# SBUF layout of the transposed memory operand: block 0 of the high and low copies moved into tensors of its own, with producers and readers re-indexed

A Trainium2 kernel in raw Bass, reviewed for correctness before it was run.

## The reference

~~~python
import math
import jax, jax.numpy as jnp
from jax import lax
import numpy as np
D_MODEL = 1024
BATCH = 1
SEQ = 256
DEPTH = 2
N_MEM = 256
XA_HEADS = 4
XA_HEAD_DIM = D_MODEL // XA_HEADS
POOL_WINDOWS = (2, 4, 8, 16)
POOL_GROUP_DIM = D_MODEL // 8
POOL_WIDTH = len(POOL_WINDOWS) * POOL_GROUP_DIM
SSM_HEAD_DIM = 64
SSM_INNER = D_MODEL
SSM_HEADS = SSM_INNER // SSM_HEAD_DIM
SSM_GROUPS = 2
SSM_STATE = 128
SSM_CONV = 4
SSM_CHUNK = 128
SSM_GN = SSM_GROUPS * SSM_STATE
SSM_CONV_DIM = SSM_INNER + 2 * SSM_GN
AB_IN = POOL_WIDTH + SSM_INNER + SSM_CONV_DIM + SSM_HEADS
AB_OUT = POOL_WIDTH + SSM_INNER
CONF_DIM = D_MODEL
CONF_KERNEL = 31
SC_DIM = D_MODEL
SC_KERNEL = 3
CD_IN = 2 * CONF_DIM + 3 * SC_DIM
CD_OUT = CONF_DIM + SC_DIM
MLP_HIDDEN = 4 * D_MODEL
N_EVEN = (DEPTH + 1) // 2
N_ODD = DEPTH // 2
RMS_EPS = 1e-6
LN_EPS = 1e-5
kernel_name = 'hybrid_pool_ssd_conformer_shortconv'
def rmsnorm(x, g):
    xf = x.astype(jnp.float32)
    y = xf * lax.rsqrt(jnp.mean(xf * xf, axis=-1, keepdims=True) + RMS_EPS)
    return (y * g.astype(jnp.float32)).astype(x.dtype)
def causal_dwconv(u, w):
    width, ch = w.shape
    return lax.conv_general_dilated(
        u, w.astype(u.dtype)[:, None, :], window_strides=(1,),
        padding=[(width - 1, 0)], dimension_numbers=('NWC', 'WIO', 'NWC'),
        feature_group_count=ch)
def pool_mixer(u, pool_w, pool_scale):
    S = u.shape[1]
    count = jnp.arange(1, S + 1, dtype=jnp.float32)[None, :, None]
    outs = []
    for g, w in enumerate(POOL_WINDOWS):
        ug = u[..., g * POOL_GROUP_DIM:(g + 1) * POOL_GROUP_DIM]
        cs = jnp.cumsum(ug.astype(jnp.float32), axis=1)
        cs_prev = jnp.pad(cs, ((0, 0), (w, 0), (0, 0)))[:, :S]
        mean = (cs - cs_prev) / jnp.minimum(count, float(w))
        outs.append((mean.astype(u.dtype) - ug) @ pool_w[g])
    return jnp.concatenate(outs, axis=-1) * pool_scale
def ssd_chunked(xh, dt, a, bm, cm):
    Bsz, S, H, P = xh.shape
    G, N = bm.shape[2], bm.shape[3]
    R = H // G
    nc = S // SSM_CHUNK
    L = SSM_CHUNK
    x = xh.reshape(Bsz, nc, L, G, R, P).astype(jnp.float32)
    dtc = dt.reshape(Bsz, nc, L, G, R)
    b = bm.reshape(Bsz, nc, L, G, N).astype(jnp.float32)
    c = cm.reshape(Bsz, nc, L, G, N).astype(jnp.float32)
    dA = dtc * a.reshape(G, R)
    cs = jnp.moveaxis(jnp.cumsum(dA, axis=2), 2, -1)
    xdt = x * dtc[..., None]
    causal = jnp.tril(jnp.ones((L, L), dtype=bool))
    diff = cs[..., :, None] - cs[..., None, :]
    decay = jnp.exp(jnp.where(causal, diff, -jnp.inf))
    cb = jnp.einsum('bclgn,bcsgn->bcgls', c, b)
    y_diag = jnp.einsum('bcgls,bcgrls,bcsgrp->bclgrp', cb, decay, xdt)
    decay_to_end = jnp.exp(cs[..., -1:] - cs)
    states = jnp.einsum('bclgn,bcgrl,bclgrp->bcgrpn', b, decay_to_end, xdt)
    chunk_decay = jnp.exp(cs[..., -1])
    def step(h, inp):
        st, dec = inp
        return dec[..., None, None] * h + st, h
    h0 = jnp.zeros((Bsz, G, R, P, N), jnp.float32)
    _, prev = lax.scan(step, h0, (jnp.moveaxis(states, 1, 0), jnp.moveaxis(chunk_decay, 1, 0)))
    prev = jnp.moveaxis(prev, 0, 1)
    y_off = jnp.einsum('bclgn,bcgrpn,bcgrl->bclgrp', c, prev, jnp.exp(cs))
    return (y_diag + y_off).reshape(Bsz, S, H, P)
def mixer_ab(h, w_in, pool_w, pool_scale, conv_w, conv_b, dt_bias, a_log, d_skip, norm_w, w_out):
    Bsz, S, _ = h.shape
    u = h @ w_in
    o1 = POOL_WIDTH
    o2 = o1 + SSM_INNER
    o3 = o2 + SSM_CONV_DIM
    pool_u, z, xbc, dt_raw = u[..., :o1], u[..., o1:o2], u[..., o2:o3], u[..., o3:]
    pool_out = pool_mixer(pool_u, pool_w, pool_scale)
    xbc = jax.nn.silu(causal_dwconv(xbc, conv_w) + conv_b)
    xs = xbc[..., :SSM_INNER]
    bm = xbc[..., SSM_INNER:SSM_INNER + SSM_GN].reshape(Bsz, S, SSM_GROUPS, SSM_STATE)
    cm = xbc[..., SSM_INNER + SSM_GN:].reshape(Bsz, S, SSM_GROUPS, SSM_STATE)
    dt = jax.nn.softplus((dt_raw + dt_bias).astype(jnp.float32))
    a = -jnp.exp(a_log.astype(jnp.float32))
    xh = xs.reshape(Bsz, S, SSM_HEADS, SSM_HEAD_DIM)
    y = ssd_chunked(xh, dt, a, bm, cm)
    y = y + d_skip.astype(jnp.float32)[:, None] * xh.astype(jnp.float32)
    gsz = SSM_INNER // SSM_GROUPS
    y = y.reshape(Bsz, S, SSM_GROUPS, gsz) * jax.nn.silu(z.astype(jnp.float32)).reshape(Bsz, S, SSM_GROUPS, gsz)
    y = y * lax.rsqrt(jnp.mean(y * y, axis=-1, keepdims=True) + RMS_EPS)
    y = y.reshape(Bsz, S, SSM_INNER) * norm_w.astype(jnp.float32)
    mix = jnp.concatenate([pool_out, y.astype(h.dtype)], axis=-1)
    return mix @ w_out
def mixer_cd(h, w_in, dw_w, dw_b, ln_g, ln_b, sc_w, w_out):
    u = h @ w_in
    v = u[..., :CONF_DIM] * jax.nn.sigmoid(u[..., CONF_DIM:2 * CONF_DIM])
    v = causal_dwconv(v, dw_w) + dw_b
    vf = v.astype(jnp.float32)
    mu = jnp.mean(vf, axis=-1, keepdims=True)
    var = jnp.mean(jnp.square(vf - mu), axis=-1, keepdims=True)
    vn = (vf - mu) * lax.rsqrt(var + LN_EPS) * ln_g.astype(jnp.float32) + ln_b.astype(jnp.float32)
    conf_out = jax.nn.silu(vn).astype(h.dtype)
    off = 2 * CONF_DIM
    bg = u[..., off:off + SC_DIM]
    cg = u[..., off + SC_DIM:off + 2 * SC_DIM]
    hh = u[..., off + 2 * SC_DIM:]
    sc_out = bg * causal_dwconv(cg * hh, sc_w)
    return jnp.concatenate([conf_out, sc_out], axis=-1) @ w_out
def cross_attn(h, mem, wq, wkv, wo):
    Bsz, S, D = h.shape
    M = mem.shape[1]
    q = (h @ wq).reshape(Bsz, S, XA_HEADS, XA_HEAD_DIM)
    kv = mem @ wkv
    k = kv[..., :D].reshape(Bsz, M, XA_HEADS, XA_HEAD_DIM)
    v = kv[..., D:].reshape(Bsz, M, XA_HEADS, XA_HEAD_DIM)
    s = jnp.einsum('bshd,bmhd->bhsm', q, k).astype(jnp.float32) / math.sqrt(XA_HEAD_DIM)
    p = jax.nn.softmax(s, axis=-1).astype(h.dtype)
    o = jnp.einsum('bhsm,bmhd->bshd', p, v).reshape(Bsz, S, D)
    return o @ wo
def sq_relu_mlp(h, w1, w2):
    r = jax.nn.relu(h @ w1)
    return (r * r) @ w2
def setup_inputs(seed: int = 0) -> dict:
    key = jax.random.key(seed)
    ks = jax.random.split(key, 26)
    f32 = jnp.float32
    def nrm(k, shape, scale):
        return scale * jax.random.normal(k, shape, f32)
    dt0 = jnp.exp(jax.random.uniform(ks[14], (N_EVEN, SSM_HEADS), f32, math.log(1e-3), math.log(1e-1)))
    return {
        'x': nrm(ks[0], (BATCH, SEQ, D_MODEL), 1.0),
        'mem': nrm(ks[1], (BATCH, N_MEM, D_MODEL), 1.0),
        'norm_gains': 1.0 + nrm(ks[2], (DEPTH, 6, D_MODEL), 0.05),
        'xa_wq': nrm(ks[3], (DEPTH, D_MODEL, D_MODEL), D_MODEL ** -0.5),
        'xa_wkv': nrm(ks[4], (DEPTH, D_MODEL, 2 * D_MODEL), D_MODEL ** -0.5),
        'xa_wo': nrm(ks[5], (DEPTH, D_MODEL, D_MODEL), D_MODEL ** -0.5),
        'mlp_w1': nrm(ks[6], (DEPTH, D_MODEL, MLP_HIDDEN), D_MODEL ** -0.5),
        'mlp_w2': nrm(ks[7], (DEPTH, MLP_HIDDEN, D_MODEL), MLP_HIDDEN ** -0.5),
        'ab_w_in': nrm(ks[8], (N_EVEN, D_MODEL, AB_IN), D_MODEL ** -0.5),
        'pool_w': nrm(ks[9], (N_EVEN, len(POOL_WINDOWS), POOL_GROUP_DIM, POOL_GROUP_DIM), POOL_GROUP_DIM ** -0.5),
        'pool_scale': 1.0 + nrm(ks[10], (N_EVEN, POOL_WIDTH), 0.1),
        'ssm_conv_w': nrm(ks[11], (N_EVEN, SSM_CONV, SSM_CONV_DIM), SSM_CONV ** -0.5),
        'ssm_conv_b': nrm(ks[12], (N_EVEN, SSM_CONV_DIM), 0.02),
        'ssm_dt_bias': dt0 + jnp.log(-jnp.expm1(-dt0)),
        'ssm_a_log': jnp.log(jax.random.uniform(ks[15], (N_EVEN, SSM_HEADS), f32, 1.0, 16.0)),
        'ssm_d': 1.0 + nrm(ks[16], (N_EVEN, SSM_HEADS), 0.1),
        'ssm_norm': 1.0 + nrm(ks[17], (N_EVEN, SSM_INNER), 0.05),
        'ab_w_out': nrm(ks[18], (N_EVEN, AB_OUT, D_MODEL), AB_OUT ** -0.5),
        'cd_w_in': nrm(ks[19], (N_ODD, D_MODEL, CD_IN), D_MODEL ** -0.5),
        'conf_dw_w': nrm(ks[20], (N_ODD, CONF_KERNEL, CONF_DIM), CONF_KERNEL ** -0.5),
        'conf_dw_b': nrm(ks[21], (N_ODD, CONF_DIM), 0.02),
        'conf_ln_g': 1.0 + nrm(ks[22], (N_ODD, CONF_DIM), 0.05),
        'conf_ln_b': nrm(ks[23], (N_ODD, CONF_DIM), 0.02),
        'sc_conv_w': nrm(ks[24], (N_ODD, SC_KERNEL, SC_DIM), SC_KERNEL ** -0.5),
        'cd_w_out': nrm(ks[25], (N_ODD, CD_OUT, D_MODEL), CD_OUT ** -0.5),
    }
def reference(x, mem, norm_gains, xa_wq, xa_wkv, xa_wo, mlp_w1, mlp_w2,
              ab_w_in, pool_w, pool_scale, ssm_conv_w, ssm_conv_b, ssm_dt_bias,
              ssm_a_log, ssm_d, ssm_norm, ab_w_out,
              cd_w_in, conf_dw_w, conf_dw_b, conf_ln_g, conf_ln_b, sc_conv_w, cd_w_out):
    for layer in range(DEPTH):
        g = norm_gains[layer]
        i = layer // 2
        h = rmsnorm(x, g[0])
        if layer % 2 == 0:
            m = mixer_ab(h, ab_w_in[i], pool_w[i], pool_scale[i], ssm_conv_w[i], ssm_conv_b[i],
                         ssm_dt_bias[i], ssm_a_log[i], ssm_d[i], ssm_norm[i], ab_w_out[i])
        else:
            m = mixer_cd(h, cd_w_in[i], conf_dw_w[i], conf_dw_b[i], conf_ln_g[i], conf_ln_b[i],
                         sc_conv_w[i], cd_w_out[i])
        x = x + rmsnorm(m, g[1])
        h = rmsnorm(x, g[2])
        x = x + rmsnorm(cross_attn(h, mem, xa_wq[layer], xa_wkv[layer], xa_wo[layer]), g[3])
        h = rmsnorm(x, g[4])
        x = x + rmsnorm(sq_relu_mlp(h, mlp_w1[layer], mlp_w2[layer]), g[5])
    return x
_drawn_inputs = setup_inputs
def setup_inputs(seed=0):
    import zlib
    import numpy as np
    out = dict(_drawn_inputs(seed))
    spreads = {}
    factors = {'ssm_conv_b': 3.001, 'conf_dw_b': 5.06, 'conf_ln_g': 3.861, 'conf_ln_b': 25.696}
    for name, (base, spread) in spreads.items():
        noise = np.random.default_rng([zlib.crc32(name.encode()), seed]).standard_normal(out[name].shape)
        drawn = base * np.exp(spread * noise) if base else spread * noise
        out[name] = __import__('jax').numpy.asarray(drawn.astype(out[name].dtype))
    for name, factor in factors.items():
        out[name] = (out[name] * factor).astype(out[name].dtype)
    return out
~~~

## The kernel before

This version passed the check below.

Parts that the change does not touch are left out, as marked.

~~~python
from contextlib import ExitStack
import numpy as np
import concourse.bass as bass
from concourse import mybir
F32 = mybir.dt.float32
F32R = mybir.dt.float32r
ALU = mybir.AluOpType
ACT = mybir.ActivationFunctionType
AX = mybir.AxisListType
P = 128
SLOTS = 6
WARM = (7, 3)
POOL_WINDOWS = (2, 4, 8, 16)
RMS_EPS, LN_EPS = 1e-6, 1e-5
class Ledger:
    def __init__(self, known):
        self.count, self.at, self.known = {}, {}, known
    def tick(self, sem, *label):
        self.count[sem] = self.count.get(sem, 0) + 1
        if label:
            assert (sem, *label) not in self.at, label
            self.at[(sem, *label)] = self.count[sem]
# ... lines 23 to 75 left out
LATE_HI = (1, 2, 2, 3, 4, 5, 5, 7)
LATE_LO = (1, 1, 2, 2, 3, 4, 5, 5)
# ... lines 78 to 173 left out
def trunk(nc, A, out, known):
    T = A["x"].shape[1]
    D = A["x"].shape[2]
    J = D // P
    HEADS = A["ssm_a_log"].shape[1]
    TT = T // P
    H2 = T * 2
    XA_SCALE = 1.0 / 16.0
    L = Ledger(known)
# ... lines 183 to 191 left out
    NU = len(units)
    pool_lo = [False] * NU
    for u in range(first[("gate", 1)], first[("out", 1, "late", 0, 0)]):
        pool_lo[u] = u % 8 != 7
    lo_count, nd, npl = [], 0, 0
    for u in range(NU):
        nd, npl = nd + (not pool_lo[u]), npl + pool_lo[u]
        lo_count.append(npl if pool_lo[u] else nd)
    use, by_use, uses = {}, {}, [0] * 8
    for label, b in bank_plan():
        assert label not in use, label
        use[label] = (b, uses[b])
        by_use[b, uses[b]] = label
        uses[b] += 1
    ctx = ExitStack()
    with ctx:
        def sb(name, shape, dt=F32, scope=ctx):
            return scope.enter_context(nc.sbuf_tensor(name, [P, *shape], dt))
        def sem(name):
            return ctx.enter_context(nc.semaphore(name))
        def skip(nbytes, scope=ctx):
            scope.enter_context(nc.sbuf_tensor(f"skip{len(skips)}", [P, nbytes // 4], F32))
            skips.append(nbytes)
        skips = []
        w_hi = sb("w_hi", [SLOTS, 2, 512], F32R)
        with ExitStack() as s:
            raw = sb("raw", [SLOTS, 2, 512], scope=s)
        w_lo = sb("w_lo", [SLOTS, 2, 512], F32R)
        xT = sb("xT", [J, T])
        skip(256)
        mem_hi, mem_lo = sb("mem_hi", [J, T], F32R), sb("mem_lo", [J, T], F32R)
        skip(192)
        h_hi, h_lo = sb("h_hi", [J, T], F32R), sb("h_lo", [J, T], F32R)
        with ExitStack() as s:
            quad_w = sb("quad_w", [64, 32], scope=s)
        k_hi, k_lo = sb("k_hi", [J, T], F32R), sb("k_lo", [J, T], F32R)
        ident, ones, tri, cbmask = sb("ident", [P]), sb("ones", [P]), sb("tri", [P]), sb("cbmask", [3 * P])
        Rrow, Nrow = sb("Rrow", [T]), sb("Nrow", [T])
        vecs = sb("vecs", [512])
        sq = sb("sq", [2, H2])
        Ssum, S2 = sb("Ssum", [H2]), sb("S2", [T])
        stat = sb("stat", [16, 8])
        rfac = sb("rfac", [16, 8])
        mhalf = sb("mhalf", [8])
        ssq = sb("ssq", [6, 4])
        skip(2240)
        with ExitStack() as s:
            v_hi, v_lo = sb("v_hi", [TT, D], F32R, s), sb("v_lo", [TT, D], F32R, s)
        with ExitStack() as s:
            my_hi, my_lo = sb("my_hi", [J, T], F32R, s), sb("my_lo", [J, T], F32R, s)
            hold = s.pop_all()
        ctx.enter_context(hold)
        with ExitStack() as s:
            xtok, memtok = sb("xtok", [TT, D], scope=s), sb("memtok", [TT, D], scope=s)
            stage = sb("stage", [2, P], scope=s)
        with ExitStack() as s:
            xdt = sb("xdt", [TT, D], scope=s)
            mp_hi, mp_lo = sb("mp_hi", [4, T], F32R, s), sb("mp_lo", [4, T], F32R, s)
            E = sb("E", [4, 3 * P], scope=s)
# ... lines 251 to 267 left out
        with ExitStack() as s:
# ... lines 269 to 276 left out
            Rsq = sb("Rsq", [T], scope=s)
            sct = sb("sct", [2, H2], scope=s)
        with ExitStack() as s:
            skip(64, s)
# ... lines 281 to 285 left out
        with ExitStack() as s:
            r_hi, r_lo = sb("r_hi", [2, 4, T], F32R, s), sb("r_lo", [2, 4, T], F32R, s)
            relu, rsq = sb("relu", [2, H2], scope=s), sb("rsq", [2, H2], scope=s)
            otok = sb("otok", [TT, D], scope=s)
            mg = sb("mg", [TT, D], scope=s)
# ... lines 291 to 294 left out
        ps = ctx.enter_context(nc.psum_tensor("ps", [P, 8, 512], F32))
# ... lines 296 to 305 left out
        GAIN, MISC, DW = 0, 128, 256
        dw = A["conf_dw_w"][0]
        KW = dw.shape[0]
        DVE_BLOCKS = J - 2
        QUAD = 4
        STEPS = (KW + QUAD - 1) // QUAD
        CQ = P // QUAD
        DW_COPIES = DVE_BLOCKS + 1 + STEPS
        SHW = T + QUAD * (STEPS - 1)
        QT = DW + P + 64
# ... lines 316 to 318 left out
        MISC_ROWS = [("convw", A["ssm_conv_w"].rearrange("a k (j p) -> (a k j) p", p=P)),
# ... lines 320 to 326 left out
        misc_at, n = {}, 0
        for name, v in MISC_ROWS:
            misc_at[name] = MISC + n
            n += v.shape[0]
        MISC_N = n
        def vec(name, j):
            return vecs[:, misc_at[name] + j:misc_at[name] + j + 1]
        def tap(k, j):
            at = DW + j * KW + k
            return vecs[:, at:at + 1]
        def shifted(b):
            return shift[:, b, 0:QUAD * SHW].rearrange("p (g x) -> p g x", g=QUAD)
        def bank(label):
            return ps[:, use[label][0], :]
        def bank2(label):
            return ps[:, use[label][0], :].rearrange("p (c t) -> p c t", c=2)
        def full(label):
            return pe_made, after("pe", label)
        def freed(engine, label):
            L.at[("free", label)] = (engine, now(engine))
        def row2(r):
            return r[:, :].unsqueeze(1).broadcast_to([P, 2, T])
        def lo_wait(u):
            return (lo_ready_pool if pool_lo[u] else lo_ready_dve), lo_count[u]
        def mixer_out(l, kt):
            if l == 0:
                return (mp_hi[:, kt, :], mp_lo[:, kt, :]) if kt < 4 else (my_hi[:, kt - 4, :], my_lo[:, kt - 4, :])
            return mh[:, kt, :], ml[:, kt, :]
        FILL = {(0, 0): ("V", 0, 0), (0, 1): ("V", 1, 0), (0, 2): ("V", 1, 1), (1, 0): ("K", 1, 1)}
        def fill_dst(seg, q):
            if seg[0] == "V":
                c = slice(512 * seg[2], 512 * seg[2] + 512)
                return v_hi[:, q, c], v_lo[:, q, c]
            c = slice(4 * seg[2] + 2 * q, 4 * seg[2] + 2 * q + 2)
            return k_hi[:, c, :], k_lo[:, c, :]
        def fill_name(seg, q):
            return seg + (q,) if seg[0] == "V" else ("K", seg[1], 2 * seg[2] + q)
        block = ctx.enter_context(nc.Block())
        @block.sync
        def _(sp_):
            def x_half(g):
                c = slice(512 * g, 512 * g + 512)
                sp_.dma_start(xtok[:, :, c], A["x"][0][:, c].rearrange("(t p) d -> p t d", p=P))\
                    .then_inc(x_landed[g], 16)
            x_half(0)
            def later_inputs():
                for name, v in MISC_ROWS:
                    r0 = misc_at[name] - MISC
                    sp_.dma_start(stage[r0:r0 + v.shape[0], 1, :], v).then_inc(vec_landed, 16)
# ... lines 376 to 402 left out
            def mem_inputs():
                sp_.dma_start(poolw[:, :, :], A["pool_w"][0].rearrange("g i o -> i g o")).then_inc(poolw_landed, 16)
                sp_.dma_start(memtok[:, :, :], A["mem"][0].rearrange("(t p) d -> p t d", p=P)).then_inc(mem_landed, 16)
            for u in range(NU):
                if u == 4:
# ... lines 408 to 435 left out
        def _(pe):
# ... lines 437 to 637 left out
            for k in range(J // 4):
                for g in range(4):
                    mm = nc.tensor.matmul(ps[32 * g:32 * g + 32, use[("dt",)][0], 0:T], wdtg[:, 4 * k + g, :],
                                          xT[:, 4 * k + g, :], start=(k == 0), stop=(k == J // 4 - 1),
                                          skip_group_check=True)
# ... lines 643 to 647 left out
            for t in range(TT):
                mm = nc.tensor.matmul(bank(("dtT",))[:, t * HEADS:(t + 1) * HEADS], dtT[:, t * P:(t + 1) * P],
                                      vecs[:, ID32:ID32 + HEADS], start=True, stop=True)
            mm.then_inc(*finish(("dtT",)))
            pe.wait_ge(mem_landed, 16)
            for i in range(4):
                transposes(("memT", i), [((c * TT + t) * P, memtok[:, t, (2 * i + c) * P:(2 * i + c + 1) * P], P)
                                         for c in range(2) for t in range(TT)])
            project(("xbc", 2), [("xbc", 2, 0), ("xbc", 2, 1)], h_src)
            project(("z", 0), [("z", 0, 0), ("z", 0, 1)], h_src)
            pe.wait_ge(pool_made, after("pool", "dA"))
            acquire(("cs",))
            dt_ = sp[:, 8, :].rearrange("p (t h) -> p t h", t=TT)
            dA = sp[:, 9, :].rearrange("p (t h) -> p t h", t=TT)
            for t in range(TT):
                nc.tensor.matmul(bank(("cs",))[:, t * HEADS:(t + 1) * HEADS], tri[:, :], dA[:, t, :],
                                 start=True, stop=True)
            nc.tensor.matmul(bank(("cs",))[:, 2 * HEADS:3 * HEADS], ones[:, :], dA[:, 0, :],
                             start=True, stop=True).then_inc(*finish(("cs",)))
            pe.wait_ge(act_made, after("act", "xc", 3))
            for i in range(4):
                t, q = i // 2, i % 2
                transposes(("xsT", i), [(c * P, xc[:, 4 * q + c, t * P:(t + 1) * P], P) for c in range(4)])
            project(("z", 1), [("z", 1, 0), ("z", 1, 1)], h_src)
            pe.wait_ge(act_made, after("act", "xc", 5))
            for g in range(2):
                acquire(("cb", g))
                nc.tensor.matmul(bank(("cb", g))[:, 0:T], xc[:, 8 + g, 0:P], xc[:, 10 + g, :], start=True, stop=True)
                nc.tensor.matmul(bank(("cb", g))[:, T:T + P], xc[:, 8 + g, P:T], xc[:, 10 + g, P:T],
                                 start=True, stop=True).then_inc(*finish(("cb", g)))
            def mem_src(kt):
                return mem_hi[:, kt, :], mem_lo[:, kt, :]
            def y_pair(i):
                for h in (2 * i, 2 * i + 1):
                    yb = ("y", h // 4)
                    if h % 4 == 0:
                        acquire(yb)
                    pe.wait_ge(dve_made, after("dve", "EC", h))
                    dst = ps[64 * (h % 2):64 * (h % 2) + 64, use[yb][0], :].rearrange("p (c t) -> p c t", c=2)
                    nc.tensor.matmul(dst[:, i % 2, :], xdt[:, 0, h * 64:(h + 1) * 64], E[:, h % 4, 0:T],
                                     start=True, stop=False, skip_group_check=True)
                    mm = nc.tensor.matmul(dst[:, i % 2, P:T], xdt[:, 1, h * 64:(h + 1) * 64], E[:, h % 4, T:T + P],
                                          start=False, stop=True, skip_group_check=True)
                    if h % 4 == 3:
                        mm.then_inc(*finish(yb))
                        L.also("pe", "head", h)
                    else:
                        mm.then_inc(pe_made, tick("pe", "head", h))
            def row_pair(i):
                acquire(("rows", i))
                for hh in range(2):
                    for t in range(TT):
                        mm = nc.tensor.matmul(bank(("rows", i))[:, hh * T + t * P:hh * T + (t + 1) * P],
                                              dA[:, t, 2 * i + hh:2 * i + hh + 1].broadcast_to([P, P]), tri[:, :],
                                              start=True, stop=True)
                mm.then_inc(*finish(("rows", i)))
# ... lines 704 to 707 left out
            project(("pool", 0), pool_banks, h_src, only=[2, 3])
            pe.wait_ge(dve_made, after("dve", "mem", 3))
            for i in range(8):
                g = i // 4
                project(("K", 0, g), [("K", 0, g, 0), ("K", 0, g, 1)], mem_src, only=[i % 4], tail=1)
                if i + 2 < 8:
                    row_pair(i + 2)
# ... lines 715 to 717 left out
                if i == 5:
                    pe.wait_ge(poolw_landed, 16)
                    for n in range(2):
                        acquire(("pooled", n))
                        for c in range(2):
                            pe.wait_ge(pool_made, after("pool", "pdiff", 2 * n + c))
                            mm = nc.tensor.matmul(bank2(("pooled", n))[:, c, :], poolw[:, 2 * n + c, :],
                                                  pdiff[:, 2 * n + c, :], start=True, stop=True)
                        mm.then_inc(*finish(("pooled", n)))
# ... lines 727 to 744 left out
            def halves_turned(l, n):
                parts = [(c, i) for i in range(4) for c in range(2)]
                def turn(t, i, c):
                    src = mt[:, t, (2 * i + c) * P:(2 * i + c + 1) * P]
                    return nc.tensor.transpose(bank(("mT", l, n, i))[:, (c * TT + t) * P:(c * TT + t + 1) * P], src,
                                               ident[:, :])
                for i in range(4):
# ... lines 752 to 754 left out
                for c, i in parts:
                    turn(0, i, c)
                for c, i in parts:
                    if c == 0:
                        if i < 2:
                            pe.wait_ge(act_made, after("act", "mt", l, n, 1, i))
                        else:
                            pe.wait_ge(dve_made, after("dve", "mt", l, n, 1, i))
                    mm = turn(1, i, c)
                    if c == 1:
                        mm.then_inc(*finish(("mT", l, n, i)))
            def v_group(l, g, only):
                seg = ("V", l, g)
                for ui in only:
                    u = first[seg] + ui
                    pe.wait_ge(*lo_wait(u))
                    for i in range(2):
                        kt = 2 * ui + i
                        for t in range(TT):
                            if kt == 0:
                                acquire(seg + (t,))
                            ms = slice(t * P, (t + 1) * P)
                            wh, wl = w_hi[:, u % SLOTS, i, :], w_lo[:, u % SLOTS, i, :]
                            dst = bank(seg + (t,))
                            nc.tensor.matmul(dst, mem_hi[:, kt, ms], wh, start=(kt == 0), stop=False)
                            nc.tensor.matmul(dst, mem_hi[:, kt, ms], wl, start=False, stop=False)
                            mm = nc.tensor.matmul(dst, mem_lo[:, kt, ms], wh, start=False, stop=(kt == J - 1))
                            if kt == J - 1:
                                mm.then_inc(*finish(seg + (t,)))
                    if ui == 3:
                        L.also("pe", "unit", u)
                    else:
                        mm.then_inc(pe_made, tick("pe", "unit", u))
            def scores(l, h):
                acquire(("scores", l, h))
                pe.wait_ge(dve_made, after("dve", "q", l, h))
                pe.wait_ge(dve_made, after("dve", "K", l, h))
                for t in range(TT):
                    for c in range(2):
                        j = 2 * h + c
                        mm = three(bank2(("scores", l, h))[:, t, :],
                                   (q_hi[:, j, t * P:(t + 1) * P], q_lo[:, j, t * P:(t + 1) * P]),
                                   (k_hi[:, j, :], k_lo[:, j, :]), t == 0 and c == 0, c == 1)
                mm.then_inc(*finish(("scores", l, h)))
            def prob_T(l, h):
                pe.wait_ge(dve_made, after("dve", "prob", l, h))
                transposes(("pT", l, h), [((m * TT + t) * P, prob[:, h, t, m * P:(m + 1) * P], P)
                                          for m in range(TT) for t in range(TT)])
            def attend(l, h):
                acquire(("o", l, h))
                pe.wait_ge(dve_made, after("dve", "pT", l, h))
                pe.wait_ge(dve_made, after("dve", "V", l, h // 2, 1))
                for c in range(2):
                    for m in range(TT):
                        col = slice(h * T + c * P, h * T + (c + 1) * P)
                        mm = three(bank2(("o", l, h))[:, c, :], (v_hi[:, m, col], v_lo[:, m, col]),
                                   (pt_hi[:, h, m, :], pt_lo[:, h, m, :]), c == 0 and m == 0, m == 1)
                mm.then_inc(*finish(("o", l, h)))
            for l in range(2):
                if l == 1:
                    for n, name in enumerate([("gate", 0), ("a", 0), ("gate", 1), ("a", 1), ("cg", 0), ("hh", 0),
# ... lines 816 to 825 left out
                        else:
                            project(name, dest, h_src, ready=h_ready("in1") if n == 0 else None, tail=2 if n else 0)
                    project(("K", 1, 0, "early"), [("K", 1, 0, 0), ("K", 1, 0, 1)], mem_src, last_k=False)
                ke, kl = ((0, 4), (8, 0))[l]
                if l == 0:
                    tokens(("out", 0, "early", 0), out_banks(0, 0), mix0, k0=ke, last_k=False,
                            ready=mix_ready(0))
                    pe.wait_ge(dve_made, after("dve", "Sg", 1))
                    token_sums(("gstat",), halves(Sg[:, 0, :]) + halves(Sg[:, 1, :]))
                    tokens(("out", 0, "early", 1), out_banks(0, 1), mix0, k0=ke, last_k=False, only=[0])
                    pe.wait_ge(pool_made, after("pool", "gr"))
                    rows(("grow",), [rfac[:, 8, i:i + 1] for i in range(4)])
                    tokens(("out", 0, "early", 1), out_banks(0, 1), mix0, k0=ke, last_k=False, only=[1])
                else:
                    acquire(("conv7",))
# ... lines 841 to 943 left out
        def _(act):
# ... lines 945 to 965 left out
            for j in range(J):
                if j % 2 == 0:
                    round_to(j // 2)
                    act.wait_ge(*full(("xT", j // 2)))
                nc.scalar.activation(h_hi[:, j, :], bank2(("xT", j // 2))[:, j % 2, :], ACT.Identity,
                                     scale=gain(0, 0, j)).then_inc(act_made, tick("act", "h", "in0", j))
            for i in range(4):
                act.wait_ge(dve_made, after("dve", "h", "in0", 2 * i + 1))
                nc.scalar.activation(xT[:, 2 * i:2 * i + 2, :], bank2(("xT", i)), ACT.Copy)\
                    .then_inc(act_made, tick("act", "xTc", i))
                freed("act", ("xT", i))
# ... lines 977 to 985 left out
            act.wait_ge(*full(("R0",)))
            nc.scalar.activation(Rrow[:, :], bank(("R0",))[:, 0:T], ACT.Copy).then_inc(act_made, tick("act", "Rrow", 0))
            freed("act", ("R0",))
            act.wait_ge(ssm_landed, 16 * 4)
# ... lines 990 to 996 left out
                        .then_inc(act_made, tick("act", *(("tap0", i) if c else ())))
            def silu_pair(i):
                act.wait_ge(dve_made, after("dve", "conv", i))
                nc.scalar.activation(xc[:, 2 * i:2 * i + 2, :], xc[:, 2 * i:2 * i + 2, :], ACT.Silu)\
                    .then_inc(act_made, tick("act", "xc", i))
            F_ = first
            act.wait_ge(*full(("vecs",)))
            nc.scalar.activation(vecs[:, MISC:MISC + MISC_N], bank(("vecs",))[:, MISC:MISC + MISC_N], ACT.Copy)\
                .then_inc(act_made, tick("act", "vecs"))
            freed("act", ("vecs",))
            own()
            first_taps(0)
            first_taps(1)
            act.wait_ge(*full(("dt",)))
            nc.scalar.activation(dtT[:, :], bank(("dt",))[:, 0:T], ACT.Copy)\
                .then_inc(act_made, tick("act", "dtT"))
            freed("act", ("dt",))
            round_to(F_[("xbc", 1)] + 4)
            for i in range(2):
                silu_pair(i)
                round_to(F_[("xbc", 1)] + i + 5)
            round_to(F_[("xbc", 2)] + 3)
            for i in range(4):
                act.wait_ge(*full(("memT", i)))
                nc.scalar.activation(mem_hi[:, 2 * i:2 * i + 2, :], bank2(("memT", i)), ACT.Copy)\
                    .then_inc(act_made, tick("act", "mem", i))
            first_taps(2)
            first_taps(3)
            round_to(F_[("z", 0)])
            act.wait_ge(pool_made, after("pool", "spabs"))
            nc.scalar.activation(sp[:, 2, :], sp[:, 1, :], ACT.Exp, scale=-1.0).then_inc(act_made, tick("act", "spexp"))
            round_to(F_[("z", 0)] + 2)
            act.wait_ge(pool_made, after("pool", "sp1"))
            nc.scalar.activation(sp[:, 4, :], sp[:, 3, :], ACT.Ln).then_inc(act_made, tick("act", "spln"))
            silu_pair(2)
            round_to(F_[("z", 0)] + 3)
            silu_pair(3)
            first_taps(4)
            first_taps(5)
            round_to(F_[("z", 1)] + 1)
            act.wait_ge(*full(("cs",)))
            nc.scalar.activation(cs[:, 0:3, :], bank(("cs",))[:, 0:3 * HEADS].rearrange("p (a h) -> p a h", a=3), ACT.Copy)\
                .then_inc(act_made, tick("act", "cs"))
            freed("act", ("cs",))
            for i in range(4, 6):
                silu_pair(i)
                round_to(F_[("z", 1)] + i - 2)
            for i in range(4):
                act.wait_ge(dve_made, after("dve", "z", i))
# ... lines 1046 to 1048 left out
            def hi_of(dst, label, *name, wait=None):
                act.wait_ge(*full(label))
                if wait:
                    act.wait_ge(*wait)
                nc.scalar.activation(dst, bank2(label) if len(dst.shape) == 3 else bank(label), ACT.Copy)\
                    .then_inc(act_made, tick("act", *name))
            def y_squares(i):
# ... lines 1056 to 1060 left out
            def decay_exp(i):
                act.wait_ge(dve_made, after("dve", "cs"))
                act.wait_ge(dve_made, after("dve", "E", 2 * i + 1))
                for h in (2 * i, 2 * i + 1):
                    nc.scalar.activation(E[:, h % 4, P:2 * P], bank2(("rows", i))[:, h % 2, P:T], ACT.Exp,
                                         bias=cs[:, 3, h:h + 1]).then_inc(act_made, tick("act"))
                freed("act", ("rows", i))
# ... lines 1068 to 1094 left out
            act.wait_ge(*full(("grow",)))
            nc.scalar.activation(Rg[:, :, :], bank2(("grow",)), ACT.Copy).then_inc(act_made, tick("act", "Rg"))
            freed("act", ("grow",))
            for c in range(J):
                act.wait_ge(dve_made, after("dve", "yn", c))
                nc.scalar.activation(my_hi[:, c, :], zs[:, c, :], ACT.Copy).then_inc(act_made, tick("act", "mix", 0, 4 + c))
                round_to(F_[("out", 0, "late", 0, 0)] + LATE_HI[c])
            def attention(l):
                W = F_[("wo", l, "early", 0)]
# ... lines 1104 to 1165 left out
            for l in range(2):
                m_out = [("out", l, g, q) for g in range(2) for q in range(2)]
                if l == 1:
# ... lines 1169 to 1239 left out
                    for c in range(J):
# ... lines 1241 to 1243 left out
                        own()
                        nc.scalar.activation(mh[:, c, :], cv[:, c, :], ACT.Copy).then_inc(act_made, tick("act", "mix", 1, c))
                        round_to(F_[("out", 1, "late", 0, 0)] + LATE_HI[c])
                    for q in range(2):
# ... lines 1248 to 1322 left out
        def _(dve):
            V = nc.vector
            nu = [0]
            def low_to(u):
                while nu[0] <= min(u, NU - 1):
                    v = nu[0]
                    if not pool_lo[v]:
                        dve.wait_ge(hi_ready, v + 1)
                        V.tensor_tensor(w_lo[:, v % SLOTS, :, :], raw[:, v % SLOTS, :, :], f(w_hi[:, v % SLOTS, :, :]),
                                        ALU.subtract).then_inc(lo_ready_dve, 1)
                    nu[0] += 1
            def own():
                dve.wait_ge(dve_made, now("dve"))
            F_ = first
            def low_h(tag, l, s, j):
                dve.wait_ge(act_made, after("act", "h", tag, j))
                V.scalar_tensor_tensor(out=h_lo[:, j, :], in0=xT[:, j, :], scalar=gain(l, s, j), in1=f(h_hi[:, j, :]),
                                       op0=ALU.mult, op1=ALU.subtract).then_inc(dve_made, tick("dve", "h", tag, j))
            V.memset(mhalf[:, :], -0.5).then_inc(dve_made, tick("dve", "mhalf"))
            V.memset(upad[:, :, :, 0:3], 0.0).then_inc(dve_made, tick("dve"))
            V.memset(wdtg[:, :, :], 0.0).then_inc(dve_made, tick("dve"))
            V.memset(pu[:, :, 0:16], 0.0).then_inc(dve_made, tick("dve", "pads"))
            for j in range(J):
                if j % 2 == 0:
                    low_to(j // 2)
                dve.wait_ge(act_made, after("act", "h", "in0", j | 1))
                V.scalar_tensor_tensor(out=h_lo[:, j, :], in0=bank2(("xT", j // 2))[:, j % 2, :], scalar=gain(0, 0, j),
                                       in1=f(h_hi[:, j, :]), op0=ALU.mult, op1=ALU.subtract)\
                    .then_inc(dve_made, tick("dve", "h", "in0", j))
            low_to(4)
# ... lines 1353 to 1364 left out
            def scaled(dst, label, row, *name):
                dve.wait_ge(*full(label))
                V.tensor_tensor(dst, bank2(label), row2(row), ALU.mult)\
                    .then_inc(dve_made, tick("dve", *name))
                freed("dve", label)
            def low_of(dst, hi, label, *name):
                dve.wait_ge(act_made, after("act", *name))
                src = bank2(label) if len(dst.shape) == 3 else bank(label)
                V.tensor_tensor(dst, src, f(hi), ALU.subtract).then_inc(dve_made, tick("dve", *name))
                freed("dve", label)
            low_to(F_[("xbc", 0)] + 6)
# ... lines 1376 to 1384 left out
                        j = 2 * i + c
                        V.scalar_tensor_tensor(out=xc[:, j, :], in0=upad[:, i % 2, c, k:k + T],
                                               scalar=vec("convw", k * 12 + j), in1=xc[:, j, :],
                                               op0=ALU.mult, op1=ALU.add)\
                            .then_inc(dve_made, tick("dve", *(("conv", i) if k == 3 and c == 1 else ())))
            def scaled_u(i):
                if i >= 2:
                    dve.wait_ge(dve_made, after("dve", "conv", i - 2))
                scaled(upad[:, i % 2, :, 3:3 + T], ("xbc", i // 2, i % 2), Rrow, "u", i)
            for i in range(2):
                scaled_u(i)
            conv4(0, {2: F_[("xbc", 1)] + 3})
            conv4(1, {1: F_[("xbc", 2)]})
            dve.wait_ge(*full(("dtT",)))
            for t in range(TT):
                V.scalar_tensor_tensor(out=sp[:, 0, t * HEADS:(t + 1) * HEADS],
                                       in0=bank(("dtT",))[:, t * HEADS:(t + 1) * HEADS], scalar=rfac[:, 0, t:t + 1],
                                       in1=dtb[:, :], op0=ALU.mult, op1=ALU.add)\
                    .then_inc(dve_made, tick("dve", *(("dtv",) if t == TT - 1 else ())))
            freed("dve", ("dtT",))
            low_to(F_[("xbc", 2)] + 2)
            for i in range(2, 4):
                scaled_u(i)
            for i in range(4):
                low_of(mem_lo[:, 2 * i:2 * i + 2, :], mem_hi[:, 2 * i:2 * i + 2, :], ("memT", i), "mem", i)
            low_to(F_[("xbc", 2)] + 3)
            conv4(2, {2: F_[("z", 0)]})
            low_to(F_[("z", 0)] + 1)
            dve.wait_ge(pool_made, after("pool", "spden"))
            V.reciprocal(sp[:, 7, :], sp[:, 5, :]).then_inc(dve_made, tick("dve", "sprec"))
            conv4(3, {1: F_[("z", 0)] + 2})
            low_to(F_[("z", 0)] + 3)
            dt_ = sp[:, 8, :].rearrange("p (t h) -> p t h", t=TT)
            for i in range(4, 6):
                scaled_u(i)
            conv4(4, {1: F_[("z", 1)], 3: F_[("z", 1)] + 1})
            conv4(5, {2: F_[("z", 1)] + 2})
            dve.wait_ge(act_made, after("act", "cs"))
            V.tensor_tensor(cs[:, 3, :], cs[:, 2, :], cs[:, 0, :], ALU.subtract).then_inc(dve_made, tick("dve", "cs"))
            for i in range(4):
                t, q = i // 2, i % 2
                dve.wait_ge(*full(("xsT", i)))
                V.tensor_tensor(xdt[:, t, q * 512:(q + 1) * 512].rearrange("p (h c) -> p h c", c=64),
                                bank(("xsT", i)).rearrange("p (h c) -> p h c", c=64),
                                dt_[:, t, 8 * q:8 * q + 8].unsqueeze(2).broadcast_to([P, 8, 64]), ALU.mult)\
                    .then_inc(dve_made, tick("dve", "xdt", i))
                freed("dve", ("xsT", i))
                if i == 1:
                    low_to(F_[("z", 1)] + 3)
# ... lines 1434 to 1445 left out
            def decay(i):
                dve.wait_ge(*full(("rows", i)))
                for hh in range(2):
                    h = 2 * i + hh
                    if h >= 4:
                        dve.wait_ge(pe_made, after("pe", "head", h - 4))
                    r = bank2(("rows", i))[:, hh, :]
                    for dst, src, c in ((0, 0, 0), (2 * P, P, 1)):
                        V.tensor_scalar(E[:, h % 4, dst:dst + P], r[:, src:src + P], cs[:, c, h:h + 1], 0.0,
                                        ALU.subtract, ALU.min)\
                            .then_inc(dve_made, tick("dve", *(("E", h) if dst == 2 * P else ())))
            def masked(i):
# ... lines 1458 to 1461 left out
            def skip_y(i):
                dve.wait_ge(*full(("y", i)))
                dve.wait_ge(dve_made, after("dve", "dskip"))
                for c in range(2):
                    j = 2 * i + c
                    V.scalar_tensor_tensor(out=xc[:, j, :], in0=xc[:, j, :], scalar=dskip[:, j:j + 1],
                                           in1=bank2(("y", i))[:, c, :], op0=ALU.mult, op1=ALU.add)\
                        .then_inc(dve_made, tick("dve", *(("ys", i) if c else ())))
                freed("dve", ("y", i))
# ... lines 1471 to 1489 left out
            for i in range(8):
# ... lines 1491 to 1504 left out
                if i == 6:
                    gate_y(1)
                    for g in range(4):
                        dve.wait_ge(act_made, after("act", "mp", g | 1))
                        V.scalar_tensor_tensor(out=mp_lo[:, g, :], in0=bank2(("pooled", g // 2))[:, g % 2, :],
                                               scalar=vec("pscale", g), in1=f(mp_hi[:, g, :]), op0=ALU.mult,
                                               op1=ALU.subtract).then_inc(dve_made, tick("dve", "mix", 0, g))
                        if g % 2 == 1:
                            freed("dve", ("pooled", g // 2))
# ... lines 1514 to 1561 left out
            def x_sums(tag):
# ... lines 1563 to 1566 left out
                own()
                V.tensor_tensor(S2[:, :], Ssum[:, 0:T], Ssum[:, T:H2], ALU.add).then_inc(dve_made, tick("dve", "Sx", tag))
            def new_x(l, n, tag, gl, gs, lows):
                for j in range(J + 2):
# ... lines 1571 to 1654 left out
            def attention(l):
                W = F_[("wo", l, "early", 0)]
# ... lines 1657 to 1757 left out
            for l in range(2):
                if l == 1:
# ... lines 1760 to 1844 left out
                    own()
                    V.tensor_tensor(S2[:, :], Ssum[:, 0:T], Ssum[:, T:H2], ALU.add).then_inc(dve_made, tick("dve", "S2", "mu"))
                    low_to(F_[("out", 1, "early", 1)] + 2)
                    dve.wait_ge(*full(("mustat",)))
# ... lines 1849 to 1919 left out
        def _(pool):
            G = nc.gpsimd
            nu = [0]
            def low_to(u):
                while nu[0] <= min(u, NU - 1):
                    v = nu[0]
                    if pool_lo[v]:
                        pool.wait_ge(hi_ready, v + 1)
                        G.tensor_tensor(w_lo[:, v % SLOTS, :, :], raw[:, v % SLOTS, :, :], f(w_hi[:, v % SLOTS, :, :]),
                                        ALU.subtract).then_inc(lo_ready_pool, 1)
                    nu[0] += 1
            def own():
                pool.wait_ge(pool_made, now("pool"))
            F_ = first
# ... lines 1934 to 1960 left out
            def softplus():
# ... lines 1962 to 1966 left out
                own()
                G.tensor_tensor(sp[:, 1, :], sp[:, 1, :], sp[:, 0, :], ALU.subtract)                    .then_inc(pool_made, tick("pool", "spabs"))
                pool.wait_ge(act_made, after("act", "spexp"))
                G.tensor_scalar(sp[:, 3, :], sp[:, 2, :], 1.0, None, ALU.add).then_inc(pool_made, tick("pool", "sp1"))
# ... lines 1971 to 1991 left out
            def window(g):
# ... lines 1993 to 1995 left out
                N = T + 16
# ... lines 1997 to 2056 left out
INPUTS = ["x", "mem", "norm_gains", "xa_wq", "xa_wkv", "xa_wo", "mlp_w1", "mlp_w2", "ab_w_in", "pool_w",
          "pool_scale", "ssm_conv_w", "ssm_conv_b", "ssm_dt_bias", "ssm_a_log", "ssm_d", "ssm_norm", "ab_w_out",
          "cd_w_in", "conf_dw_w", "conf_dw_b", "conf_ln_g", "conf_ln_b", "sc_conv_w", "cd_w_out"]
def kernel(**inputs):
# ... lines 2061 to 2064 left out
    for _ in range(2):
        nc = bacc.Bacc("TRN2", target_bir_lowering=False, num_devices=1)
        A = {n: nc.dram_tensor(f"in_{n}", inputs[n].shape, F32, kind="ExternalInput").ap() for n in INPUTS}
        out = nc.dram_tensor("out_0", inputs["x"].shape, F32, kind="ExternalOutput").ap()
# ... lines 2069 to 2071 left out
~~~

## The change

The high and low float32r copies of the transposed `mem` input were two tensors of eight 128-row blocks each. The change gives block 0 its own pair, `mem0_hi` and `mem0_lo`, placed before the 192-byte pad, and keeps blocks 1 to 7 in `mem_hi` and `mem_lo` after it, so that every later buffer stays at its address. A shared `mem_src(kt)` hides the split from the K projections and the V groups. ScalarE and VectorE fill block 0 with one extra instruction each, from the same PSUM bank as before.

~~~diff
--- before.py
+++ after.py
@@ -218,10 +218,11 @@
             raw = sb("raw", [SLOTS, 2, 512], scope=s)
         w_lo = sb("w_lo", [SLOTS, 2, 512], F32R)
         xT = sb("xT", [J, T])
         skip(256)
-        mem_hi, mem_lo = sb("mem_hi", [J, T], F32R), sb("mem_lo", [J, T], F32R)
+        mem0_hi, mem0_lo = sb("mem0_hi", [T], F32R), sb("mem0_lo", [T], F32R)
         skip(192)
+        mem_hi, mem_lo = sb("mem_hi", [J - 1, T], F32R), sb("mem_lo", [J - 1, T], F32R)
         h_hi, h_lo = sb("h_hi", [J, T], F32R), sb("h_lo", [J, T], F32R)
         with ExitStack() as s:
             quad_w = sb("quad_w", [64, 32], scope=s)
         k_hi, k_lo = sb("k_hi", [J, T], F32R), sb("k_lo", [J, T], F32R)
@@ -347,8 +348,10 @@
         def row2(r):
             return r[:, :].unsqueeze(1).broadcast_to([P, 2, T])
         def lo_wait(u):
             return (lo_ready_pool if pool_lo[u] else lo_ready_dve), lo_count[u]
+        def mem_src(kt):
+            return (mem_hi[:, kt - 1, :], mem_lo[:, kt - 1, :]) if kt else (mem0_hi[:, :], mem0_lo[:, :])
         def mixer_out(l, kt):
             if l == 0:
                 return (mp_hi[:, kt, :], mp_lo[:, kt, :]) if kt < 4 else (my_hi[:, kt - 4, :], my_lo[:, kt - 4, :])
             return mh[:, kt, :], ml[:, kt, :]
@@ -674,10 +677,8 @@
                 acquire(("cb", g))
                 nc.tensor.matmul(bank(("cb", g))[:, 0:T], xc[:, 8 + g, 0:P], xc[:, 10 + g, :], start=True, stop=True)
                 nc.tensor.matmul(bank(("cb", g))[:, T:T + P], xc[:, 8 + g, P:T], xc[:, 10 + g, P:T],
                                  start=True, stop=True).then_inc(*finish(("cb", g)))
-            def mem_src(kt):
-                return mem_hi[:, kt, :], mem_lo[:, kt, :]
             def y_pair(i):
                 for h in (2 * i, 2 * i + 1):
                     yb = ("y", h // 4)
                     if h % 4 == 0:
@@ -775,11 +776,12 @@
                                 acquire(seg + (t,))
                             ms = slice(t * P, (t + 1) * P)
                             wh, wl = w_hi[:, u % SLOTS, i, :], w_lo[:, u % SLOTS, i, :]
                             dst = bank(seg + (t,))
-                            nc.tensor.matmul(dst, mem_hi[:, kt, ms], wh, start=(kt == 0), stop=False)
-                            nc.tensor.matmul(dst, mem_hi[:, kt, ms], wl, start=False, stop=False)
-                            mm = nc.tensor.matmul(dst, mem_lo[:, kt, ms], wh, start=False, stop=(kt == J - 1))
+                            m_hi, m_lo = mem_src(kt)
+                            nc.tensor.matmul(dst, m_hi[:, ms], wh, start=(kt == 0), stop=False)
+                            nc.tensor.matmul(dst, m_hi[:, ms], wl, start=False, stop=False)
+                            mm = nc.tensor.matmul(dst, m_lo[:, ms], wh, start=False, stop=(kt == J - 1))
                             if kt == J - 1:
                                 mm.then_inc(*finish(seg + (t,)))
                     if ui == 3:
                         L.also("pe", "unit", u)
@@ -1017,9 +1019,13 @@
                 round_to(F_[("xbc", 1)] + i + 5)
             round_to(F_[("xbc", 2)] + 3)
             for i in range(4):
                 act.wait_ge(*full(("memT", i)))
-                nc.scalar.activation(mem_hi[:, 2 * i:2 * i + 2, :], bank2(("memT", i)), ACT.Copy)\
+                if i == 0:
+                    nc.scalar.activation(mem0_hi[:, :], bank(("memT", 0))[:, 0:T], ACT.Copy)\
+                        .then_inc(act_made, tick("act"))
+                c = 1 if i == 0 else 0
+                nc.scalar.activation(mem_hi[:, 2 * i - 1 + c:2 * i + 1, :], bank2(("memT", i))[:, c:2, :], ACT.Copy)\
                     .then_inc(act_made, tick("act", "mem", i))
             first_taps(2)
             first_taps(3)
             round_to(F_[("z", 0)])
@@ -1405,9 +1411,17 @@
             low_to(F_[("xbc", 2)] + 2)
             for i in range(2, 4):
                 scaled_u(i)
             for i in range(4):
-                low_of(mem_lo[:, 2 * i:2 * i + 2, :], mem_hi[:, 2 * i:2 * i + 2, :], ("memT", i), "mem", i)
+                if i:
+                    low_of(mem_lo[:, 2 * i - 1:2 * i + 1, :], mem_hi[:, 2 * i - 1:2 * i + 1, :], ("memT", i), "mem", i)
+                else:
+                    dve.wait_ge(act_made, after("act", "mem", 0))
+                    V.tensor_tensor(mem0_lo[:, :], bank(("memT", 0))[:, 0:T], f(mem0_hi[:, :]), ALU.subtract)\
+                        .then_inc(dve_made, tick("dve"))
+                    V.tensor_tensor(mem_lo[:, 0, :], bank(("memT", 0))[:, T:H2], f(mem_hi[:, 0, :]), ALU.subtract)\
+                        .then_inc(dve_made, tick("dve", "mem", 0))
+                    freed("dve", ("memT", 0))
             low_to(F_[("xbc", 2)] + 3)
             conv4(2, {2: F_[("z", 0)]})
             low_to(F_[("z", 0)] + 1)
             dve.wait_ge(pool_made, after("pool", "spden"))
~~~

## The check

The check is the build for the chip, then a run in the instruction-level simulator with its race detector on. The run must end, and the outputs must be finite and agree with the reference within bounds. The ways it can end:

A. it passes
B. a data race: two accesses to the same memory (SBUF, PSUM or DRAM) that nothing orders, a PSUM bank conflict among them
C. a semaphore race: a wait that different increments can meet, or an increment or clear that is not ordered with a wait and can change what the wait sees
D. deadlock or hang: instructions wait on each other for ever, whether the build finds the cycle, the simulator stops, or the run times out
E. NaN or inf turns up in an output or on the way
F. wrong values: finite, but they differ from the reference by more than the check allows
G. a read of memory that was never written or still holds another tile's data, or an access out of bounds
H. the build refuses the kernel: no space, an operand or instruction that the hardware rules do not allow, or a check of the builder such as low-precision accumulation
I. the chip stops the program with an error

## The review, before the run

**Space and addresses.** T is 256, so one block of 4-byte elements is 1024 bytes per partition. Before, the region was 8192 + 8192 + 192 = 16576 bytes after `skip(256)`. After, it is 1024 + 1024 + 192 + 7168 + 7168 = 16576. `h_hi` and everything later start where they did, so the deliberate overlays (`raw` under `w_lo`, `quad_w` under `k_hi`, the scoped buffers higher up) are untouched. All new sizes are multiples of 64 bytes. The new tensors live in `ctx`, and nothing shown shares their bytes.

**Indices on ScalarE.** For i = 0, `c` is 1: the copy goes to `mem_hi[:, 0:1, :]` from `bank2(...)[:, 1:2, :]`, which is kt 1. Block 0 comes from `bank(("memT", 0))[:, 0:T]`, the first half of that bank. For i = 1, 2, 3, `c` is 0 and the destinations are 1:3, 3:5 and 5:7, that is kt 2 to 7. Shapes match on both sides, and all seven slots plus block 0 are written, so no unwritten bytes are read.

**Indices on VectorE.** For i > 0 the slices `2 * i - 1:2 * i + 1` are the same 1:3, 3:5, 5:7. For i = 0, `mem0_lo` takes columns 0:T and `mem_lo[:, 0, :]` takes T:H2, with H2 = 512. Each subtraction uses the matching high tensor. Each instruction has one PSUM input.

**Readers.** `mem_src(kt)` returns `mem0_*` for kt 0 and index `kt - 1` otherwise, so kt 7 reads index 6, the last. Both branches yield [P, T] access patterns. `v_group` slices them with `m_hi[:, ms]`, the same data as `mem_hi[:, kt, ms]` before. The start and stop flags are unchanged. The function moved to the enclosing scope, where the PE block still sees it.

**Order, ScalarE to VectorE.** The extra copy carries `tick("act")` and precedes the one labelled `("act", "mem", 0)`. VectorE waits for `after("act", "mem", 0)`, and the engine issues in order, so that wait covers both copies.

**Order, VectorE to PE.** PE waits `pe.wait_ge(dve_made, after("dve", "mem", 3))` before the first K projection. That count is later than both block-0 subtractions, and through them it covers the ScalarE copies. No label was dropped or doubled.

**PSUM bank release.** `freed("dve", ("memT", 0))` comes after both reads of the bank. The next owner therefore waits for the second subtraction. ScalarE finished its reads before VectorE started, so the two engines do not meet in that bank.

**Counts.** `act_made` and `dve_made` each gain one increment. Thresholds come from the ledger, and the kernel is built twice with `known`, so later waits shift by themselves. Unlabelled ticks already exist, as in `decay_exp` and the `upad` memset. Each semaphore still has one incrementing engine.

**Deadlock.** No wait was added in a new direction. ScalarE still needs only `memT` from PE, and VectorE needs only ScalarE.

**Local names.** `c` is assigned in the ScalarE body; the visible loops that use `c` set it themselves. `m_hi` and `m_lo` are local to `v_group`.

**Numerics.** Values, rounding to float32r and accumulation order are the same as before.

**Least trusted place.** A direct `mem_hi[:, kt, ...]` or `mem_lo` in the omitted PE code, such as the fill work named by `FILL`, would now be off by one block, or out of range at kt 7. Every visible PE reader goes through `mem_src`, and the omitted parts are stated to be unaffected, so this is a small residue.

Chances: A 93%, B 1.5%, C 0.5%, D 1%, E 0.5%, F 1.5%, G 0.5%, H 1%, I 0.5%.

Forecast: A

## The result

The version passed the check. It also gave the right result on a Trainium2 chip.

## Which parts matter

Each of these was run through the same check:

- the change without its part at lines 779 to 781 (from `nc.tensor.matmul(dst, mem_hi[:, kt, ms], wh, start=(kt == 0), stop=Fal`) of the kernel before: was refused by the build ("IndexError: index 7 for dimension 1 is out of range [0, 7) for [128, 7, 256]. Note bass does not support negative indexing. /   line 872, in _: boundary(l, 0, (lambda us: v_group(0, 0, us)) if l == 0 else /   line 745, in boundary: filler([2, 3])")
- the change without its part at lines 1021 to 1021 (from `nc.scalar.activation(mem_hi[:, 2 * i:2 * i + 2, :], bank2(("memT", i))`) of the kernel before: was refused by the build ("IndexError: slice (Some(6), Some(8), None) for dimension 1 is out of range [0, 7] for [128, 7, 256] /   line 2079, in kernel: counts = trunk(nc, A, out, counts) /   line 945, in trunk: @block.scalar")
- the change without its part at lines 1409 to 1409 (from `low_of(mem_lo[:, 2 * i:2 * i + 2, :], mem_hi[:, 2 * i:2 * i + 2, :], (`) of the kernel before: was refused by the build ("IndexError: slice (Some(6), Some(8), None) for dimension 1 is out of range [0, 7] for [128, 7, 256] /   line 2075, in kernel: counts = trunk(nc, A, out, counts) /   line 1328, in trunk: @block.vector")

## Why

The change is a re-indexing. It holds because every producer and reader of the memory operand moved to the same new map: block 0 in `mem0_hi` and `mem0_lo`, block kt at index kt - 1 otherwise.

**Readers.** `mem_src(kt)` carries the map in one line: `return (mem_hi[:, kt - 1, :], mem_lo[:, kt - 1, :]) if kt else (mem0_hi[:, :], mem0_lo[:, :])`. For kt 7 the index is 6, the last of seven. `v_group` used to index the tensors directly and now takes `m_hi, m_lo = mem_src(kt)`. With that part left out, the build refused the kernel with "index 7 for dimension 1 is out of range [0, 7) for [128, 7, 256]", reached from `v_group`. Before that point the old line would have taken block kt + 1 for each kt from 0 to 6, which is in range. The last index is what the refusal names.

**ScalarE writes.** The destination `2 * i - 1 + c:2 * i + 1` gives 0:1, 1:3, 3:5 and 5:7 over i = 0 to 3, and block 0 has its own copy from `bank(("memT", 0))[:, 0:T]`. Left in its old form, the slice at i = 3 is 6:8, and the build refused it.

**VectorE writes.** The slices `2 * i - 1:2 * i + 1` match for i = 1 to 3, and two separate subtractions serve i = 0. The old form was refused at 6:8 too. So each of these three re-indexings is necessary: with any one of them left in its old form the build refuses the kernel, and no wrong numbers are reached.

**ScalarE to VectorE.** Trip 0 now has two copies. The first has an unlabelled `tick("act")` and the second carries `("act", "mem", 0)`. VectorE waits `after("act", "mem", 0)`, which covers both. With the label on the first copy, VectorE could have read `mem_hi[:, 0, :]` before it was written, while ScalarE was still reading the same bank (not run). In the Trainium skill, "PSUM — Partial Sum Buffer" counts two such reads at once on one bank and quadrant as a collision.

**Release of the bank.** `freed("dve", ("memT", 0))` records VectorE's count after both subtractions. Placed between them, it would record a count that does not cover the read of `T:H2`, so the next owner's wait for the release would not by itself cover that read (not run).

**VectorE to PE.** `pe.wait_ge(dve_made, after("dve", "mem", 3))` stands before the K projections. Its count is later than both block-0 subtractions, and VectorE waited for ScalarE before each of its own, so all sixteen block writes are covered.

**Space.** Before, 8192 + 8192 + 192 bytes per partition. After, 1024 + 1024 + 192 + 7168 + 7168, the same 16576. Later buffers therefore keep their addresses and the overlays their partners.

**What is not settled.** No run removed a wait, moved a label or changed the layout's size, so the ordering arguments rest on the code and on the pass. No run shows a slip that stays in range, such as exchanging the two halves of the bank for i = 0 on both engines. By the code that would exchange blocks 0 and 1 and give finite, wrong values.

## On a chip

This version was run on a Trainium2 chip and gave the right result, so the simulator pass is confirmed there for that run. By the PSUM page, two engines reading one bank and quadrant at the same time is an error on the chip that returns wrong data, so VectorE's subtractions have to wait for ScalarE's copies; for the bank that holds block 0 the code has that wait in `after("act", "mem", 0)`.

## The review in hindsight

The forecast was right. The deciding steps were the counts of the slices over all four trips on both engines, with the check that "kt 7 reads index 6, the last", and the observation that the labelled increment sits on the second of the two ScalarE copies.

The review put least trust in a direct `mem_hi[:, kt, ...]` left behind, and said it "would now be off by one block, or out of range at kt 7". The run without the `v_group` part bears this out: the build refused index 7. The pass of the whole change, and its right result on the chip, close that doubt for the omitted code. No real flaw shows in the argument.

## What to carry to other kernels

When one block is split off an operand, list every writer and reader and evaluate the new index at the first and last trip; here an old index in any of three places ran past the shortened tensor and the build refused it. Do not count on the bounds check for a slip that stays in range, because it tests the range and not which block is meant. Where one instruction becomes two, check that the label other engines wait for is on the second and that the bank is released after the last read; by the PSUM page, two engines in one bank and quadrant at once are an error.
